# A change to a kernel

A Trainium2 kernel in raw Bass. Each change is traced through the code before it is run; then its result is given, and at the end why.

## The inputs

From the reference program:

~~~python
D_MODEL = 1024
BATCH = 1
SEQ = 256
DEPTH = 1
HEAD_DIM = 64
HEADS_PER_GROUP = 8
ATTN_GROUPS = ((128, 1), (512, 4), (2048, 16))
N_GROUPS = len(ATTN_GROUPS)
N_ATTN_HEADS = N_GROUPS * HEADS_PER_GROUP
ATTN_WIDTH = HEADS_PER_GROUP * HEAD_DIM
QKV_WIDTH = N_GROUPS * 3 * ATTN_WIDTH
BLOCK = 128
POOL_WINDOWS = (2, 4, 8, 16)
POOL_GROUPS = len(POOL_WINDOWS)
POOL_WIDTH = D_MODEL // 2
PGW = POOL_WIDTH // POOL_GROUPS
NUM_BUCKETS = 32
MAX_DISTANCE = 2048
EPS = 1e-6
SPLIT_SIZES = (QKV_WIDTH, ATTN_WIDTH, POOL_WIDTH, POOL_WIDTH, D_MODEL, D_MODEL)
SPLIT_POINTS = (QKV_WIDTH,
                QKV_WIDTH + ATTN_WIDTH,
                QKV_WIDTH + ATTN_WIDTH + POOL_WIDTH,
                QKV_WIDTH + ATTN_WIDTH + 2 * POOL_WIDTH,
                QKV_WIDTH + ATTN_WIDTH + 2 * POOL_WIDTH + D_MODEL)
IN_WIDTH = QKV_WIDTH + ATTN_WIDTH + 2 * POOL_WIDTH + 2 * D_MODEL
DEPTH_2 = 2
GRID_W = 64
CTX_LEN = 256
MIX_HALF = D_MODEL // 2
RET_HEADS = 4
def setup_inputs(seed=0):
    out = dict(first_inputs(seed))
    for name, value in second_inputs(seed + 1).items():
        if name != "x":
            out[name + "_2"] = value
    return out
def setup_inputs(seed=0):
    import zlib
    import numpy as np
    out = dict(_drawn_inputs(seed))
    spreads = {}
    factors = {'norm_g': 3.026,
     'b_ada': 8.0,
     'ev_gla_gk_b_2': 8.0,
     'ev_gla_norm_g_2': 28.425,
     'od_sink_2': 35.451}
    for name, (base, spread) in spreads.items():
        noise = np.random.default_rng([zlib.crc32(name.encode()), seed]).standard_normal(out[name].shape)
        drawn = base * np.exp(spread * noise) if base else spread * noise
        out[name] = __import__('jax').numpy.asarray(drawn.astype(out[name].dtype))
    for name, factor in factors.items():
        out[name] = (out[name] * factor).astype(out[name].dtype)
    return out
~~~

## The kernel

This version passes the check below. Parts that the changes do not touch are left out, as marked.

~~~python
import math
from contextlib import ExitStack
import numpy as np
import concourse.bass as bass
from concourse import mybir
P = 128
D = 1024
KT = D // P
S = 256
NT = S // P
HEADS, HD, GROUPS = 8, 64, 3
DILS = (1, 4, 16)
# ... lines 13 to 15 left out
RH, DK, DV = 4, 64, 128
RANK, TAU = 16, 16.0
CH = 64
QH, KVH, AHD = 16, 4, 64
ALPHA = (2.0 * 2) ** 0.25
EPS_RMS, EPS_LN = 1e-6, 1e-5
NEG = -1e30
UC = 256
W_IN, EV_IN = 8192, 3104
HI, LO, LEAD, GSP, GSA, GSB = 4, 6, 3, 8, 3, 2
# ... lines 26 to 33 left out
def constants():
    p = np.arange(P)
    parts, at, n = [], {}, 0
# ... lines 37 to 42 left out
        at[name] = (n, a.shape[1])
# ... lines 44 to 83 left out
class Count:
# ... lines 85 to 89 left out
    def at(self, back=0):
        return self.n - back
def build(nc, a, out, cst, at, keep, scratch):
# ... lines 93 to 95 left out
    with ctx:
        sems = {}
        def sem(name):
            if name not in sems:
                sems[name] = ctx.enter_context(nc.semaphore(name))
            return sems[name]
# ... lines 102 to 118 left out
        stat = sb("stat", [P, 64])
# ... lines 120 to 123 left out
        bank = [ctx.enter_context(nc.psum_tensor(f"bank{i}", [P, 512], f32)) for i in range(8)]
# ... lines 125 to 127 left out
        ident, anti = const("ident"), const("anti")
        xres = sb("xres", [P, NT, D])
# ... lines 130 to 179 left out
        T = 2 * S
# ... lines 181 to 209 left out
        with ExitStack() as e:
            Y = sb("Y", [P, 4, D], where=e)
            bns = sb("bns", [P, 4, 4, 6], where=e)
            bna = sb("bna", [P, 4, 8], where=e)
            with ExitStack() as e2:
# ... lines 215 to 220 left out
                gtmp = sb("gtmp", [P, T], where=e2)
            grow = {2: grow_ev[:, 0:1, :], 3: grow_ev[:, 1:2, :], 4: Y[:, 2:4, :], 5: Y[:, 0:2, :], 6: Y[:, 2:4, :]}
# ... lines 223 to 232 left out
            o_hi, o_lo = [flat(a_hi)[:, i * 2048:(i + 1) * 2048].rearrange("p (k n) -> p k n", k=KT) for i in range(2)]
# ... lines 234 to 238 left out
        R = [cres[:, i, :] for i in range(2)] + [xres[:, i, :] for i in range(2)]
# ... lines 240 to 246 left out
        def split_pair(u, n=KT * UC):
            return whi[u % HI][:, 0:n], wlo[u % LO][:, 0:n]
# ... lines 249 to 251 left out
        def add(w, c0, cols, banks, kt=KT, k0=0):
# ... lines 253 to 268 left out
        U_EV = len(units)
# ... lines 270 to 282 left out
        U_QKV = len(units)
# ... lines 284 to 288 left out
        U_OD = len(units)
        for c0 in range(0, D, UC):
            add(a["od_w_out_2"][0], c0, UC, 1)
        U_M1 = len(units)
# ... lines 293 to 297 left out
        before = [0]
# ... lines 299 to 333 left out
                   6: (before[U_EV + 12], before[U_EV + 12] + 1)}
        KV_OUT = 10
        U_Q = 88
        LOOP_Q = [[0, 1], [2, 3], [], [4, 5], [6, 7], [], [], []]
        LN_CALL = [0, 2, 4, 5]
        LN_T0 = [24, 32, 40, 48, 56]
# ... lines 340 to 346 stand in the diff
        def at_(v, r, per):
            return v if r is None else v + r * per
        PAIR0, PAIR1 = before[U_EV + 4], before[U_EVO]
        seen, slot = [0] * 4, []
        for t in range(before[-1]):
            i = t % 2 if 24 <= t < 32 else (t - before[U_QKV + 2]) % 2 if before[U_QKV + 2] <= t < before[U_OD] else t % 2 if PAIR0 <= t < PAIR1 and PAIR0 % 2 == 0 else t % 4 if t < PAIR0 else (t - PAIR1) % 4
            slot.append((i, seen[i]))
            seen[i] += 1
        def bk(t):
            return slot[t][0]
        def nth(t):
            return slot[t][1]
        def taken(eng, b):
            eng.wait_ge(free[bk(b)], nth(b) + 1)
        def normalised(eng, call, i):
            eng.wait_ge(ln_odd if i % 2 else ln_even, call + 1)
# ... lines 363 to 365 left out
        load_w, load_k, load_c, load_i, load_v, load_x, load_f = sem("load_w"), sem("load_k"), sem("load_c"), sem("load_i"), sem("load_v"), sem("load_x"), sem("load_f")
        raw_full = [sem(f"raw_full{i}") for i in range(LO)]
        graw_full = [sem(f"graw_full{i}") for i in range(GSA + GSB)]
        pre_full = [sem(f"pre_full{i}") for i in range(GSP)]
        sum_step, pattern = sem("sum_step"), sem("pattern")
        gemv_done, gemv_row, aff_done = sem("gemv_done"), sem("gemv_row"), sem("aff_done")
        hi_done, lo_done, tile_done = sem("hi_done"), sem("lo_done"), sem("tile_done")
        free = [sem(f"bank_free{i}") for i in range(4)]
        vsum, red_done, mod_done = sem("vsum"), sem("red_done"), sem("mod_done")
        filled = sem("filled")
        tr_full, tr_tmp, tr_hi, tr_lo = sem("tr_full"), sem("tr_tmp"), sem("tr_hi"), sem("tr_lo")
        vchain = sem("vector_chain")
        vec_t, vec_c, cvec_done = sem("vec_t"), sem("vec_c"), sem("cvec_done")
        line_mm, line_done, line_out, strip_full = sem("line_mm"), sem("line_done"), sem("line_out"), [sem("strip_full0"), sem("strip_full1")]
        sq_sum, root, x_scaled = sem("sq_sum"), sem("root"), sem("x_scaled")
        mz_part = sem("mz_part")
        pool_mm, pool_ev, mz_tmp = sem("pool_mm"), sem("pool_ev"), sem("mz_tmp")
        at_s, at_mx, at_p, at_t, at_pt, at_pv, at_z = [sem(n) for n in ("at_s", "at_mx", "at_p", "at_t", "at_pt", "at_pv", "at_z")]
        merged, merged_hi, merged_lo = sem("merged"), sem("merged_hi"), sem("merged_lo")
        za_t, at_high, at_low = sem("za_t"), sem("at_high"), sem("at_low")
        rowb, rowb_done = sem("rowb"), sem("rowb_done")
        x_new = sem("x_new")
        load_ctx, load_gk, load_th, load_ln, load_cr = [sem(n) for n in ("load_ctx", "load_gk", "load_th", "load_ln", "load_cr")]
        z_mm, la_done, lg_done = sem("z_mm"), sem("la_done"), sem("lg_done")
        bc_mm, ex_done, qk_done, kt_mm, kir_done, kv_mm, kv_done, s_mm, sc_done, sp_done, o_mm, ss_done, gy_done = \
            [sem(n) for n in ("bc_mm", "ex_done", "qk_done", "kt_mm", "kir_done", "kv_mm", "kv_done", "s_mm",
                              "sc_done", "sp_done", "o_mm", "ss_done", "gy_done")]
        achain, y_scaled = sem("act_chain"), sem("y_scaled")
        q_wide, k_wide, zeroed = sem("q_wide"), sem("k_wide"), sem("zeroed")
        ey_t, ey_hi, ey_lo = sem("ey_t"), sem("ey_hi"), sem("ey_lo")
        ln_var, ln_root, ln_inv, ln_even, ln_odd = [sem(n) for n in ("ln_var", "ln_root", "ln_inv", "ln_even", "ln_odd")]
        sq_done, hid_hi, hid_lo = sem("sq_done"), sem("hid_hi"), sem("hid_lo")
        out_done = sem("out_done")
        load_sk, kq_t, kq_hi, kq_ev, vhi_done = [sem(n) for n in ("load_sk", "kq_t", "kq_hi", "kq_ev", "vhi_done")]
        wa_s, wa_max, wa_exp, wa_rc, wa_n, wa_t, wa_hi, wa_lo, wa_pv, wa_oh, wa_o = [
            sem(n) for n in ("wa_s", "wa_max", "wa_exp", "wa_rc", "wa_n", "wa_t", "wa_hi", "wa_lo", "wa_pv", "wa_oh", "wa_o")]
        wa_sx = sem("wa_sx")
        PAIRS, L_BANK, TQ_BANK = QH // 2 * NT, ((4, 5), (2, 3)), (6, 7, 0, 1)
        def pair(n):
            return n // 4, (n // 2) % 2, 4 * (n // 4) + 2 * (n % 2)
        anti_done = sem("anti_done")
        parts = nc.dram_tensor("distance_parts", [HEADS, 2 * GROUPS * 384], f32r).ap()
# ... lines 408 to 433 left out
        def _(sp_):
# ... lines 435 to 437 left out
            def load(u):
                src, kt, cols, _ = units[u]
# ... lines 440 to 452 left out
            for d in range(2):
                cs = slice(d * RH * DK, (d + 1) * RH * DK)
# ... lines 455 to 557 left out
        def _(pe):
            def col_unit(u, hi, lo, T, b, part=(0, 9)):
                _, kt, cols, banks = units[u]
                wh, wl = [w.rearrange("p (k n) -> p k n", k=kt) for w in split_pair(u, kt * cols)]
                pe.wait_ge(lo_done, u + 1)
                per = 512 // T
# ... lines 564 to 574 left out
            def row_unit(u, hi, lo, tiles, b):
                _, kt, cols, banks = units[u]
                wh, wl = [w.rearrange("p (k n) -> p k n", k=kt) for w in split_pair(u, kt * cols)]
# ... lines 578 to 589 left out
            def col_half(u, c0, hi, lo, b, part=(0, 1), t0=None):
                wh, wl = [w.rearrange("p (k n) -> p k n", k=KT) for w in split_pair(u)]
# ... lines 592 to 603 left out
            def row_half(u, s, hi, lo, part=(0, 1), ready=None):
                b = place[u, s]
                wh, wl = [w.rearrange("p (k n) -> p k n", k=KT) for w in split_pair(u)]
                pe.wait_ge(lo_done, u + 1)
                pe.wait_ge(free[bk(b)], nth(b))
                for n in part:
                    o, ms = bank[bk(b)][:, n * UC:(n + 1) * UC], slice((2 * s + n) * P, (2 * s + n + 1) * P)
# ... lines 611 to 624 left out
            def turn_half(call, tiles):
                for i in tiles:
                    normalised(pe, call, i)
                turn_rows(Y[:, tiles[0]:tiles[0] + 2, :])
# ... lines 629 to 733 left out
            wh, wl = [w.rearrange("p (k n) -> p k n", k=KT) for w in split_pair(0)]
            for k in range(KT):
                pe.wait_ge(tr_lo, k + 1)
                for m in range(NT):
                    ms = slice(m * P, (m + 1) * P)
                    for j, (w, x) in enumerate(((wh, h_hi), (wl, h_hi), (wh, h_lo))):
                        mm = nc.tensor.matmul(bank[0][:, m * UC:(m + 1) * UC], x[:, k, ms], w[:, k, :],
                                              skip_group_check=True, start=(k == 0 and j == 0 and m == 0),
# ... lines 742 to 874 left out
            def low_rank(s):
                b = place[U_EV, s]
                wh, wl = [w.rearrange("p (k n) -> p k n", k=KT) for w in split_pair(U_EV, KT * 2 * RANK)]
# ... lines 878 to 1022 left out
            def evo_tile(j, ks):
                u, b = U_EVO + j, place[U_EVO + j, 0]
                wh, wl = [w.rearrange("p (k n) -> p k n", k=KT) for w in split_pair(u)]
                pe.wait_ge(lo_done, u + 1)
                for n in range(2):
                    for k in ks:
                        for i, (w, x) in enumerate(((wh, a_hi), (wh, a_lo), (wl, a_hi))):
                            mm = nc.tensor.matmul(bank[bk(b)][:, n * UC:(n + 1) * UC], x[:, k, n * P:(n + 1) * P], w[:, k, :],
                                                  start=(n == 0 and k == 4 and i == 0), stop=(k == 3 and i == 2),
                                                  skip_group_check=True)
                if 3 in ks:
                    mm.then_inc(tile_done, 1)
# ... lines 1035 to 1082 left out
            def mlp(u0, hi, lo, Tn, mh, ml, hid0, vecs, js, r, hid=None):
                def at(v, per):
                    return v + r * per
                per, tiles = 8 * Tn // 256, Tn // P
                ht = 4 * Tn // 256
                for j in js:
                    u, b = u0 + j, before[u0 + j]
                    wh, wl = [w.rearrange("p (k n) -> p k n", k=KT) for w in split_pair(u + 8 * r)]
# ... lines 1091 to 1096 stand in the diff
                            pe.wait_ge(free[bk(bt)], at(nth(bt), per // 4))
                        w = 512 // per_bank
                        o = bank[bk(bt)][:, (n % per_bank) * w:(n % per_bank + 1) * w]
                        if u + 8 * r == len(units) - 1 and n == 1:
                            o = bank[6][:, 0:w]
                        for k in range(KT):
                            if j == 4 and n == 0:
                                pe.wait_ge(hid_lo, at(hid0 + (hid[k] if hid else k * ht // KT + 1), ht))
                            if j < 4:
                                trio = [(wh[:, k, n * P:(n + 1) * P], hi[:, k, 0:Tn]), (wl[:, k, n * P:(n + 1) * P], hi[:, k, 0:Tn]),
                                        (wh[:, k, n * P:(n + 1) * P], lo[:, k, 0:Tn])]
                            else:
                                trio = [(mh[:, k, n * P:(n + 1) * P], wh[:, k, :]), (mh[:, k, n * P:(n + 1) * P], wl[:, k, :]),
                                        (ml[:, k, n * P:(n + 1) * P], wh[:, k, :])]
                            for i, (x, y) in enumerate(trio):
                                mm = nc.tensor.matmul(o, x, y, start=(k == 0 and i == 0), stop=(k == KT - 1 and i == 2))
                        if u + 8 * r == len(units) - 1:
                            mm.then_inc(last_half if n else tile_done, 1)
                        elif n % per_bank == per_bank - 1:
                            mm.then_inc(tile_done, 1)
                    if vecs and j in (2, 5):
                        loop_reduce(j, at)
            def loop_reduce(j, at):
                pe.wait_ge(vsum, at(8 * (j // 3 + 1), 16))
                pe.wait_ge(mod_done, at(22 + j // 3, 2))
# ... lines 1122 to 1125 left out
            M0_ARGS = (U_M0, a_hi, a_lo, T, m_hi, m_lo, 0, True)
            col_half(U_M0, 0, a_hi, a_lo, place[U_M0, 0], t0=LN_T0[0])
            col_half(U_M0 + 1, 0, a_hi, a_lo, place[U_M0 + 1, 0], part=(0,))
            turn_half(1, (2, 3))
            col_half(U_M0 + 1, 0, a_hi, a_lo, place[U_M0 + 1, 0], part=(1,))
            col_half(U_M0 + 2, 0, a_hi, a_lo, place[U_M0 + 2, 0])
            col_half(U_M0, S, a_hi, a_lo, place[U_M0, 1], t0=LN_T0[1])
            gate_rows((M0C + 40, M0 + 40), ROW_BANKS[4])
# ... lines 1134 to 1141 stand in the diff
            row_half(U_LAST, 0, m_hi, m_lo, ready=(hid_lo, lambda k: 24 + k + 1))
            row_half(U_LAST + 1, 0, m_hi, m_lo)
            loop_reduce(5, lambda v, per: v + 3 * per)
            row_half(U_LAST + 2, 0, m_hi, m_lo)
            row_half(U_LAST + 3, 0, m_hi, m_lo)
            second_half(U_LAST, 2, m_hi, m_lo, len(vblocks))
            def transpose_q(j):
                taken(pe, before[U_QKV + 2 + j])
# ... lines 1150 to 1155 left out
            def window_logits(n):
# ... lines 1157 to 1165 left out
                for e in range(2):
# ... lines 1167 to 1169 left out
                    nc.tensor.matmul(o[:, cut:cut + P], eye_r[:, :], edge_r[:, qt * P:(qt + 1) * P],
                                     start=False, stop=True, skip_group_check=True).then_inc(wa_s, 1)
# ... lines 1172 to 1218 left out
            for n in range(PAIRS + 4):
                if n < PAIRS:
                    window_logits(n)
                if n == 0:
                    row_unit(U_QKV + 5, a_hi, a_lo, range(NT, TILES), before[U_QKV + 5])
# ... lines 1224 to 1226 left out
                    pe.wait_ge(wa_exp, 2 * PAIRS)
                    gate_rows((M1 + 16,), ROW_BANKS[5])
                if n >= 4:
                    window_values(n - 4)
                if 2 <= n < PAIRS + 2:
# ... lines 1232 to 1241 stand in the diff
            for r in (1, 2, 3):
                mlp(*M1_ARGS, range(8), r)
        @block_.scalar
        def _(act):
            def split_hi(u):
                if u >= len(units):
                    return
                _, kt, cols, _b = units[u]
                act.wait_ge(raw_full[u % LO], 16 * (u // LO + 1))
                if u >= HI:
                    act.wait_ge(tile_done, freed[u - HI])
                nc.scalar.activation(split_pair(u, kt * cols)[0], landing(u, kt * cols), ACT.Copy).then_inc(hi_done, 1)
            def take(b):
                act.wait_ge(tile_done, b + 1)
                return bank[bk(b)]
# ... lines 1257 to 1270 left out
            for m in range(NT):
                nc.scalar.activation(flat(za), xres[:, m, :], ACT.Square, accum_out=stat[:, m:m + 1]).then_inc(sq_sum, 1)
                act.wait_ge(sq_sum, m + 1)
            act.wait_ge(vec_c, 3)
            nc.scalar.activation(stat[:, 2:4], stat[:, 0:2], ACT.Sqrt, bias=stat[:, 40:41], scale=1.0 / D).then_inc(root, 1)
# ... lines 1276 to 1291 left out
            act.wait_ge(tr_full, KT)
            act.wait_ge(aff_done, 1)
            for k in range(KT):
                if k >= 4:
                    act.wait_ge(tr_lo, k - 3)
                nc.scalar.activation(tr4[k % 4], X_BANK[k][:, (k % 2) * S:(k % 2 + 1) * S], ACT.Identity,
                                     bias=mod[:, k:k + 1], scale=aff[:, 0, k:k + 1]).then_inc(tr_tmp, 1)
            split_hi(1)
            split_hi(2)
            for u in range(U_GATES):
# ... lines 1302 to 1307 left out
                src = take(b)[:, :].rearrange("p (m n) -> p m n", m=2)
# ... lines 1309 to 1336 left out
            for n, (h2, qt) in enumerate(steps):
                W = P * (qt + 1)
                for e in range(2):
# ... lines 1340 to 1343 left out
                    last = nc.scalar.activation(prob[e][:, 0:(3 - qt) * W], bank[A_BANK[e][0]][:, 0:(3 - qt) * W], ACT.Exp,
                                                bias=stat[:, c + 2:c + 3], accum_out=stat[:, c + 4:c + 5])
                    if qt:
                        last = nc.scalar.activation(prob[e][:, 2 * W:3 * W], bank[A_BANK[e][1]][:, 0:W], ACT.Exp,
                                                    bias=stat[:, c + 2:c + 3], accum_out=stat[:, c + 5:c + 6])
# ... lines 1349 to 1366 left out
            def affine_rows(t0, c0, scale, shift):
# ... lines 1368 to 1370 left out
                for k in range(KT):
# ... lines 1372 to 1374 left out
                    nc.scalar.activation(trh[k % 4], bank[4 + k // 2][:, (k % 2) * S:(k % 2 + 1) * S], ACT.Identity,
                                         bias=shift(k), scale=scale(k)).then_inc(tr_tmp, 1)
# ... lines 1377 to 1391 left out
            link = Count()
# ... lines 1393 to 1400 left out
            def queries(s):
                b = place[U_EV + 1, s]
                src = take(b)[:, :].rearrange("p (n t) -> p n t", n=2)
# ... lines 1404 to 1501 left out
            def head_roots(g):
                cs = slice(4 - 4 * g, 8 - 4 * g)
# ... lines 1504 to 1589 left out
                                         bank[((4, 5), (6, 4))[s][i]][:, :].rearrange("p (k t) -> p k t", k=2), ACT.Copy).then_inc(ey_hi, 1)
            gemv_take(20)
            gemv_take(21)
            def norm_part(call, y0, r0):
                act.wait_ge(ln_var, call + 1)
                nc.scalar.activation(bna[:, y0:y0 + 2, 2], bna[:, y0:y0 + 2, 1], ACT.Sqrt, bias=stat[:, 41:42]).then_inc(ln_root, 1)
# ... lines 1596 to 1601 stand in the diff
                affine_rows(LN_T0[call], c0, lambda k: aff[:, g, k:k + 1], lambda k: aff[:, g + 1, k:k + 1])
            def second_half(call, nxt):
                norm_part(call, 0, 0)
                split_hi(nxt)
                split_hi(nxt + 1)
                affine_half(call, 0)
                split_hi(nxt + 2)
                split_hi(nxt + 3)
                norm_part(call + 1, 2, 2)
            def hidden(bt, t, dst, src):
                act.wait_ge(tile_done, bt + 1)
                nc.scalar.activation(rel_[:, :], bank[bk(bt)][:, :], ACT.Relu).then_inc(free[bk(bt)], 1)
                act.wait_ge(sq_done, t + 1)
                nc.scalar.activation(dst, src, ACT.Copy).then_inc(hid_hi, 1)
# ... lines 1616 to 1623 left out
            act.wait_ge(res_done, 3)
            take_rows(4)
            for j in range(3):
                if j:
                    split_hi(U_M0 + j + LEAD)
                hidden_half(j, 1, 3 + j)
            split_hi(U_M0 + 3 + LEAD)
            for i in range(2):
                hidden(before[U_M0 + 3] + i, 6 + i, m_hi[:, 6 + i, :], sq_[:, :])
            for j in range(4, 8):
                split_hi(U_M0 + j + LEAD)
            def mlp(u0, Tn, mh, hid0, r, lead=8):
                def at(v, per):
                    return v + r * per
                per = 8 * Tn // 256
# ... lines 1639 to 1645 stand in the diff
                    if j == 0:
                        act.wait_ge(tile_done, at(before[u0], per))
                    for i in range(tn):
                        bt, t = before[u0 + j] + i, tn * j + i
                        act.wait_ge(tile_done, at(bt + 1, per))
# ... lines 1651 to 1656 stand in the diff
            second_half(2, U_QKV)
            def take_transposed(n):
                act.wait_ge(kq_t, n + 1)
                src = bank[4 + n if n < KVH else TQ_BANK[n - KVH]][:, :]
                if n < KVH:
                    nc.scalar.activation(k_hi[:, n, :], src, ACT.Copy).then_inc(kq_hi, 1)
                else:
                    j = n - KVH
                    for half in range(2):
                        hs = slice(64 * half, 64 * half + 64)
                        last = nc.scalar.activation(q_both[hs, 4 * j + half:4 * j + 4:2, :],
                                                    src[hs, :].rearrange("p (a b) -> p a b", a=2), ACT.Copy, scale=AHD ** -0.5)
# ... lines 1669 to 1673 left out
            src = take(b)[:, :].rearrange("p (m h n) -> p m h n", m=2, h=KVH)
# ... lines 1675 to 1677 left out
            last.then_inc(free[bk(b)], 1)
            affine_half(3, S)
            value_rows(0)
            split_hi(U_QKV + 1 + LEAD)
            value_rows(1)
            nc.scalar.activation(eye_r[:, :], ident, ACT.Copy)
            nc.scalar.activation(edge_r[:, :], const("edge"), ACT.Copy)
            for u in range(U_QKV + 2, U_OD):
                split_hi(u + LEAD)
                j = u - U_QKV
                if j == 2:
                    for n in range(KVH):
                        take_transposed(n)
# ... lines 1691 to 1696 stand in the diff
                if n >= 2:
                    act.wait_ge(wa_t, 2 * n - 2)
                for e in range(2):
                    nc.scalar.activation(prob1[2 * (n % 2) + e][:, 0:T], bank[L_BANK[n % 2][e]][:, :], ACT.Exp, bias=w[:, 1, e:e + 1],
                                         accum_out=w[:, 2, e:e + 1]).then_inc(wa_exp, 1)
                nc.scalar.activation(w[:, 4, :], w[:, 3, :], ACT.Exp).then_inc(wa_sx, 1)
# ... lines 1703 to 1723 left out
                    take_transposed(5 + n)
                if n >= 6 and n % 2 == 0:
                    window_out((n - 6) // 2)
                if n == PAIRS + 3:
                    take_rows(5)
# ... lines 1729 to 1742 stand in the diff
            def link(ins):
                ins.then_inc(vchain, 1)
                chain.up()
                dve.wait_ge(vchain, chain.at())
            def split_lo(u):
                if u >= len(units):
                    return
                _, kt, cols, _b = units[u]
                n = kt * cols
                dve.wait_ge(hi_done, u + 1)
                nc.vector.tensor_tensor(split_pair(u, n)[1], landing(u, n), bf(whi[u % HI], n), ALU.subtract).then_inc(lo_done, 1)
            def take(b):
                dve.wait_ge(tile_done, b + 1)
                return bank[bk(b)]
# ... lines 1757 to 1774 left out
            nc.vector.tensor_copy(stat[:, 42:43], stat[:, 40:41]).then_inc(vec_c, 2)
# ... lines 1776 to 1786 left out
            def first_low(k):
                dve.wait_ge(tr_hi, k + 1)
                nc.vector.tensor_tensor(h_lo[:, k, :], tr4[k % 4], h_hi[:, k, :].bitcast(f32), ALU.subtract).then_inc(tr_lo, 1)
# ... lines 1790 to 1797 left out
            for g in range(GROUPS):
                dve.wait_ge(line_mm, g + 1)
                link(nc.vector.tensor_copy(line[:, 0, g, :], LINE_BANK[g][0:HEADS, 0:384]))
                nc.vector.tensor_tensor(line[:, 1, g, :], LINE_BANK[g][0:HEADS, 0:384], line[:, 0, g, :].bitcast(f32),
                                        ALU.subtract).then_inc(line_done, 1)
# ... lines 1803 to 1934 left out
            for u in range(36, 40):
                split_lo(u + LEAD)
                b, j = before[u], u - 36
                cs = slice(j * UC, (j + 1) * UC)
                v = take(b)[:, :].rearrange("p (m n) -> p m n", m=2)
                ins = nc.vector.tensor_tensor(tmpa[:, :, cs], v, spread(grow_a[:, cs], [[0, 2], [1, UC]]), ALU.mult)
# ... lines 1941 to 1951 left out
            def keys(s):
                b = place[U_EV + 2, s]
                src = take(b)[:, :].rearrange("p (n t) -> p n t", n=2)
# ... lines 1955 to 2027 left out
            def unit_scale(g, tiles):
                cs = slice(4 - 4 * g, 8 - 4 * g)
# ... lines 2030 to 2032 left out
            def unit_norm(g):
                cs = slice(4 - 4 * g, 8 - 4 * g)
# ... lines 2035 to 2111 left out
            for s in range(2):
                for i in range(2):
                    dve.wait_ge(ey_hi, 5 + 2 * s + i)
                    cs = slice(s * S, (s + 1) * S)
# ... lines 2116 to 2131 left out
            def gated_stats(b, g, dst, j, y0, alpha=None):
                cs = slice(j * UC, (j + 1) * UC)
                take(b)
                dve.wait_ge(vchain, add_gated(b, nth(b) + 1, g, dst, cs, gtmp, alpha))
                for m in range(2):
                    last = nc.vector.bn_stats(bns[:, y0 + m, j, :], dst[:, m, cs])
                if j == 3:
                    link(last)
            def finish_norm(call, y0, r0):
                for i in range(y0, y0 + 2):
                    last = nc.vector.bn_aggr(bna[:, i, 0:2], bns[:, i, :, :])
                last.then_inc(ln_var, 1)
                dve.wait_ge(ln_root, call + 1)
                link(nc.vector.reciprocal(bna[:, y0:y0 + 2, 3], bna[:, y0:y0 + 2, 2]))
                nc.vector.scalar_tensor_tensor(out=bna[:, y0:y0 + 2, 4], in0=bna[:, y0:y0 + 2, 0], scalar=-1.0,
                                               in1=bna[:, y0:y0 + 2, 3], op0=ALU.mult, op1=ALU.mult).then_inc(ln_inv, 1)
                nc.vector.tensor_scalar(Y[:, y0, :], R[r0], bna[:, y0, 0:1], bna[:, y0, 3:4], ALU.subtract, ALU.mult)\
                    .then_inc(ln_even, 1)
# ... lines 2150 to 2159 left out
            def residual(k, i):
                dve.wait_ge(load_ln, 32 * (k + 1))
                normalised(dve, LN_CALL[k] + (i // 2 if k < 2 else 0), i)
                dst, alpha = R[i if k < 2 else i + 2], (ALPHA, 1.0)[k % 2]
                link(nc.vector.scalar_tensor_tensor(out=dst, in0=Y[:, i, :], scalar=alpha, in1=lrow[:, 0, :],
                                                    op0=ALU.mult, op1=ALU.mult))
                nc.vector.scalar_tensor_tensor(out=dst, in0=lrow[:, 1, :], scalar=alpha, in1=dst,
                                               op0=ALU.mult, op1=ALU.add).then_inc(res_done, 1)
# ... lines 2168 to 2192 left out
            def hidden(bt, t, ml, mh):
                dve.wait_ge(free[bk(bt)], nth(bt) + 1)
                if t:
                    dve.wait_ge(hid_lo, t)
                nc.vector.tensor_tensor(sq_[:, :], rel_[:, :], rel_[:, :], ALU.mult).then_inc(sq_done, 1)
                dve.wait_ge(hid_hi, t + 1)
                src = sq_[:, :] if len(ml.shape) == 2 else sq_[:, :].rearrange("p (m n) -> p m n", m=2)
                nc.vector.tensor_tensor(ml, src, mh.bitcast(f32), ALU.subtract).then_inc(hid_lo, 1)
            def hidden_half(j, s, t):
                hidden(place[U_M0 + j, s], t, *[m[:, 2 * j:2 * j + 2, s * S:(s + 1) * S] for m in (m_lo, m_hi)])
            def loop_quarters(j, at, r):
                for i in LOOP_Q[j]:
                    qq = U_Q + i
                    s_, v_ = gfull(qq)
                    dve.wait_ge(s_, at(v_, 16 * 8 // GSB))
                    for kk in range(2):
                        kt = (i % 4) * 2 + kk
                        if kt == 0:
                            nc.vector.tensor_scalar(acc[:, :], vslot(qq)[:, kk, :], cvec[:, 1, kt:kt + 1],
                                                    None, ALU.mult).then_inc(vsum, 1)
                            continue
                        dve.wait_ge(vsum, at(2 * i + kk, 16))
                        nc.vector.scalar_tensor_tensor(
                            out=acc[:, :], in0=vslot(qq)[:, kk, :], scalar=cvec[:, 1, kt:kt + 1],
                            in1=acc[:, :], op0=ALU.mult, op1=ALU.add).then_inc(vsum, 1)
            def take_loop_mod(n, at, r):
                dve.wait_ge(red_done, at(n + 1, 2))
                o = 4 * (n - 22) if r is None else r * 8 + 4 * (n - 22)
# ... lines 2221 to 2240 stand in the diff
                    nc.vector.scalar_tensor_tensor(out=xres[:, m, hs], in0=xres[:, m, hs], scalar=bna[:, m, 3:4], in1=lrow[:, 1, hs],
                                                   op0=ALU.mult, op1=ALU.add).then_inc(res_done, 1)
            def mlp(u0, Tn, mh, ml, hid0, vecs, r, lead=8, js=range(8), stats=False):
                def at(v, per):
                    return v + r * per
                per = 8 * Tn // 256
# ... lines 2247 to 2253 stand in the diff
                    if vecs:
                        loop_quarters(j, at, r)
                    if vecs and j == 6:
                        take_loop_mod(23, at, r)
                    if j == 4:
                        dve.wait_ge(res_done, RES[1] if tn == 2 else RES[3])
                        dve.wait_ge(rowb_done, 4 if tn == 2 else 6)
                    for i in range(tn):
                        bt, t = before[u0 + j] + i, tn * j + i
                        if j < 4:
                            dve.wait_ge(free[bk(bt)], at(nth(bt) + 1, per // 4))
                            if t or hid0:
                                dve.wait_ge(hid_lo, at(hid0 + t, ht))
                            nc.vector.tensor_tensor(sq_[:, :], rel_[:, :], rel_[:, :], ALU.mult).then_inc(sq_done, 1)
                            dve.wait_ge(hid_hi, at(hid0 + t + 1, ht))
# ... lines 2269 to 2274 stand in the diff
                        elif stats:
                            gated_stats(before[u0] + r * per + per // 2 + j - 4, grow[6][:, 0], xres, j - 4, 0)
                        else:
                            dve.wait_ge(tile_done, at(bt + 1, per))
                            add_gated(bt, at(nth(bt) + 1, per // 4), grow[4 if tn == 2 else 6][:, i],
                                      (cres, xres)[i] if tn == 2 else xres, slice((j - 4) * UC, (j - 3) * UC), trB[bt % 2])
            first = lambda v, per: v
# ... lines 2282 to 2299 left out
            M0_ARGS = (U_M0, T, m_hi, m_lo, 0, True)
# ... lines 2301 to 2315 left out
            def rotate(src, m, dst):
                heads = lambda v: spread(v, [[AHD, 4], [AHD // 2, 2], [1, AHD // 4]])
                q4 = AHD // 4
                cs, sn = [spread(const(n)[:, m * 2 * q4:(m + 1) * 2 * q4], [[0, 4], [q4, 2], [1, q4]]) for n in ("cos", "sin")]
# ... lines 2320 to 2327 left out
            def low_transposed(n):
                dve.wait_ge(kq_hi, n + 1)
                src = bank[4 + n if n < KVH else TQ_BANK[n - KVH]][:, :]
                if n < KVH:
                    nc.vector.tensor_tensor(k_lo[:, n, :], src, k_hi[:, n, :].bitcast(f32), ALU.subtract).then_inc(kq_ev, 1)
# ... lines 2333 to 2341 left out
            def low_values(s):
                dve.wait_ge(vhi_done, s + 1)
                b = place[U_QKV + 1, s]
                nc.vector.tensor_tensor(v_lo[:, 2 * s:2 * s + 2, :], bank[bk(b)][:, :].rearrange("p (m n) -> p m n", m=2),
                                        v_hi[:, 2 * s:2 * s + 2, :].bitcast(f32), ALU.subtract).then_inc(free[bk(b)], 1)
# ... lines 2347 to 2351 left out
            src = take(b)
# ... lines 2353 to 2359 left out
            last.then_inc(free[bk(b)], 1)
            split_lo(U_QKV + 1 + LEAD)
            low_values(1)
            dve.wait_ge(res_done, RES[2])
            def query_rows(j):
                b = before[U_QKV + 2 + j]
                src = take(b)
# ... lines 2367 to 2370 left out
                last.then_inc(free[bk(b)], 1)
# ... lines 2372 to 2383 left out
            def window_sum(n):
# ... lines 2385 to 2387 left out
                nc.vector.reciprocal(w[:, 6, :], w[:, 5, :]).then_inc(wa_rc, 1)
            def window_low(n):
                for e in range(2):
                    dve.wait_ge(wa_hi, 2 * n + e + 1)
                    nc.vector.tensor_tensor(pT_lo[:, :, 2 * (n % 2) + e, :], bank[6 + e][:, :].rearrange("p (b q) -> p b q", b=4),
                                            pT_hi[:, :, 2 * (n % 2) + e, :].bitcast(f32), ALU.subtract).then_inc(wa_lo, 1)
            def window_out(g):
                kv_, qt = g // 2, g % 2
                dve.wait_ge(wa_oh, g + 1)
                for half in range(2):
                    w = (slice(64 * half, 64 * half + 64), slice(2 * kv_, 2 * kv_ + 2), slice(qt * P, (qt + 1) * P))
                    last = nc.vector.tensor_tensor(
                        o_lo[w], bank[g % 2][0:AHD, :].rearrange("p (a b q) -> p a b q", a=2, b=2)[:, :, half, :],
                        o_hi[w].bitcast(f32), ALU.subtract)
                last.then_inc(wa_o, 1)
            dve.wait_ge(load_sk, 16)
            link(nc.vector.tensor_scalar(nsink, sink, -1.0, None, ALU.mult))
            for j in range(3):
                split_lo(U_QKV + 2 + j + LEAD)
                query_rows(j)
                if j == 0:
                    for n in range(KVH):
# ... lines 2410 to 2421 stand in the diff
                    window_sum(n - 1)
                if n in (1, 2):
                    low_transposed(5 + n)
                if n >= 6 and n % 2 == 0:
                    window_out((n - 6) // 2)
            dve.wait_ge(rowb_done, 5)
# ... lines 2428 to 2435 stand in the diff
            M1_ARGS = (U_M1, S, *half_m, 32, False)
            for r in range(3):
                mlp(*M1_ARGS, r)
            mlp(*M1_ARGS, 3, lead=8 - LEAD, stats=True)
INS = ["x", "c", "norm_g", "w_ada", "b_ada", "w_in", "pool_w", "pool_scale", "w_attn_br", "w_pool_br", "w_out",
# ... lines 2441 to 2443 left out
def kernel(**inputs):
# ... lines 2445 to 2452 left out
    table, at, keep = constants()
# ... lines 2454 to 2460 left out
~~~

## The check

Each version is built for the chip and then run in the instruction-level simulator with its race detector on. The run must end, and the outputs must be finite and agree with the reference within bounds. A version can fail by a data race, a semaphore race, a deadlock, NaN or inf, wrong values, a read of memory that it has not written, or a refusal by the build. The simulator fills memory that was never written with NaN and refuses most reads of bytes that still belong to an earlier tile. The race detector takes semaphore waits and drains, with what follows from them, as order. Queue order serves between TensorE's matmuls and transposes, except in the row-tile case below; on another engine it does not order a compute instruction's write after an earlier compute instruction's read, whatever the distance. It also counts as data races, when nothing orders them, two engines on one PSUM bank and 32-partition quadrant, reads included; two matmuls from different row tiles of one tiling mode into one bank and quadrant; and two Pool instructions in which different Q7 cores both read or both write the same 16 partitions, the cores being counted from each operand's start partition. A wait on an engine's compute instruction covers its earlier compute instructions. Most reads of SBUF or PSUM bytes last written under another tensor's name are refused, padding included.

## Change 1, to the kernel above

~~~diff
--- before.py
+++ after.py
@@ -340,7 +340,7 @@
         EV_T0 = (8, 16)
         LN_AFF = [0, 2, 4, 6, 0]
         HID_FIRST = [4, 4, 5, 5, 6, 6, 7, 8]
-        res_done, last_half = sem("res_done"), sem("last_half")
+        res_done, last_half, od_half = sem("res_done"), sem("last_half"), sem("od_half")
         RES = [0, 4, 6, 8, 12]
         ROW_BANKS = {2: (0, 1), 3: (0, 1), 4: (4, 5, 6, 7), 5: (4, 5), 6: (6, 7)}
         TILES = 4
@@ -1091,6 +1091,20 @@
                     pe.wait_ge(lo_done, u + 8 * r + 1)
                     n_out = 2 if j < 4 else tiles
                     per_bank = 512 // Tn if j < 4 else 2
+                    if j == 4 and Tn == S:
+                        pe.wait_ge(free[bk(b)], at(nth(b), per // 4))
+                        for ks in (range(6), range(6, KT)):
+                            for n in range(tiles):
+                                ms = slice(n * P, (n + 1) * P)
+                                for k in ks:
+                                    if n == 0:
+                                        pe.wait_ge(hid_lo, at(hid0 + k * ht // KT + 1, ht))
+                                    for i, (x, y) in enumerate(((mh[:, k, ms], wh[:, k, :]), (mh[:, k, ms], wl[:, k, :]),
+                                                                (ml[:, k, ms], wh[:, k, :]))):
+                                        mm = nc.tensor.matmul(bank[bk(b)][:, n * UC:(n + 1) * UC], x, y, skip_group_check=True,
+                                                              start=(n + k + i == 0), stop=(k == KT - 1 and i == 2))
+                        mm.then_inc(tile_done, 1)
+                        continue
                     for n in range(n_out):
                         bt = b + n // per_bank
                         if n % per_bank == 0:
@@ -1134,8 +1148,9 @@
             col_half(U_M0 + 1, S, a_hi, a_lo, place[U_M0 + 1, 1])
             col_half(U_M0 + 2, S, a_hi, a_lo, place[U_M0 + 2, 1])
             pe.wait_ge(rowb_done, 4)
+            mlp(*M0_ARGS, (3,), 0)
             loop_reduce(2, lambda v, per: v)
-            mlp(*M0_ARGS, range(3, 8), 0, hid=HID_FIRST)
+            mlp(*M0_ARGS, range(4, 8), 0, hid=HID_FIRST)
             for r in (1, 2):
                 mlp(*M0_ARGS, range(8), r)
             mlp(*M0_ARGS, range(4), 3)
@@ -1232,10 +1247,26 @@
                     window_turn(n - 2)
             gate_rows((M1 + 40,), ROW_BANKS[6])
             pe.wait_ge(wa_o, PAIRS // 2)
-            for u in range(U_OD, U_M1):
+            for u in range(U_OD, U_M1 - 1):
                 row_unit(u, o_hi, o_lo, range(NT), before[u])
+            wh, wl = [w.rearrange("p (k n) -> p k n", k=KT) for w in split_pair(U_M1 - 1)]
+            b = before[U_M1 - 1]
+            pe.wait_ge(lo_done, U_M1)
+            pe.wait_ge(free[bk(b)], nth(b))
             pe.wait_ge(rowb_done, 6)
-            turn_half(4, (0, 1))
+            for m, o in enumerate((bank[7], bank[bk(b)])):
+                for k in range(KT):
+                    for j, (w, x) in enumerate(((wh, o_hi), (wh, o_lo), (wl, o_hi))):
+                        mm = nc.tensor.matmul(o[:, 0:UC], x[:, k, m * P:(m + 1) * P], w[:, k, :],
+                                              start=(k == 0 and j == 0), stop=(k == KT - 1 and j == 2))
+                mm.then_inc(tile_done if m else od_half, 1)
+            for m in range(NT):
+                normalised(pe, 4, m)
+                for k in range(KT):
+                    mm = nc.tensor.transpose(bank[4 + k // 2][:, (k % 2) * S + m * P:(k % 2) * S + (m + 1) * P],
+                                             Y[:, m, k * P:(k + 1) * P], ident)
+                    if m:
+                        mm.then_inc(tr_full, 1)
             col_half(U_M1, 0, a_hi, a_lo, before[U_M1], t0=LN_T0[4])
             M1_ARGS = (U_M1, a_hi, a_lo, S, *half_m, 32, False)
             mlp(*M1_ARGS, range(1, 8), 0)
@@ -1596,6 +1627,10 @@
                 act.wait_ge(ln_inv, call + 1)
                 nc.scalar.activation(Y[:, y0 + 1, :], R[r0 + 1], ACT.Identity, bias=bna[:, y0 + 1, 4:5],
                                      scale=bna[:, y0 + 1, 3:4]).then_inc(ln_odd, 1)
+            def tile_roots(after):
+                for m in range(NT):
+                    act.wait_ge(ln_var, after + m + 1)
+                    nc.scalar.activation(bna[:, m:m + 1, 2], bna[:, m:m + 1, 1], ACT.Sqrt, bias=stat[:, 41:42]).then_inc(ln_root, 1)
             def affine_half(call, c0):
                 g = LN_AFF[call]
                 act.wait_ge(aff_done, 3 + LN_CALL.index(call - call % 2))
@@ -1639,7 +1674,7 @@
                 ht = 4 * Tn // 256
                 for j in range(8):
                     tn = Tn // 256
-                    if j < lead:
+                    if j < lead and (j >= 4 or tn == 2):
                         split_hi(u0 + 8 * r + j + LEAD)
                     if j >= 4:
                         continue
@@ -1651,6 +1686,8 @@
                         nc.scalar.activation(rel_[:, :], bank[bk(bt)][:, :], ACT.Relu).then_inc(free[bk(bt)], 1)
                         act.wait_ge(sq_done, at(hid0 + t + 1, ht))
                         nc.scalar.activation(flat(mh)[:, 512 * t:512 * t + 512], sq_[:, :], ACT.Copy).then_inc(hid_hi, 1)
+                    if j < lead and tn == 1:
+                        split_hi(u0 + 8 * r + j + LEAD)
             for r in (1, 2):
                 mlp(U_M0, T, m_hi, 0, r)
             mlp(U_M0, T, m_hi, 0, 3, lead=5)
@@ -1691,6 +1728,7 @@
                 elif j < 5:
                     take_transposed(KVH + j - 3)
             act.wait_ge(load_sk, 16)
+            nc.scalar.activation(stat[:, 61:62], stat[:, 41:42], ACT.Exp)
             def window_exp(n):
                 h0, w = pair(n)[2], wst[:, n % 2, :, :]
                 act.wait_ge(wa_max, n + 1)
@@ -1729,14 +1767,12 @@
             take_rows(6)
             for u in range(U_OD, U_M1):
                 split_hi(u + LEAD)
-            norm_part(4, 0, 2)
+            tile_roots(4)
             affine_half(4, 0)
             for r in range(3):
                 mlp(U_M1, S, half_m[0], 32, r)
             mlp(U_M1, S, half_m[0], 32, 3, lead=8 - LEAD)
-            for m in range(NT):
-                act.wait_ge(ln_var, 6 + m)
-                nc.scalar.activation(bna[:, m:m + 1, 2], bna[:, m:m + 1, 1], ACT.Sqrt, bias=stat[:, 41:42]).then_inc(ln_root, 1)
+            tile_roots(6)
         @block_.vector
         def _(dve):
             chain = Count()
@@ -2221,20 +2257,27 @@
                 c = [M1 + 16, 72 + 16]
                 nc.vector.tensor_tensor(mod[:, bass.ds(o + c[0], 4)], bank[7][:, 0:4], biasT[:, bass.ds(o + c[1], 4)], ALU.add)\
                     .then_inc(mod_done, 1)
+            def tile_stats(src, g, m, alpha, b=None):
+                cs, ms = slice(3 * UC, 4 * UC), slice(m * UC, (m + 1) * UC)
+                first = nc.vector.tensor_tensor(gtmp[:, ms], src, g[:, cs], ALU.mult)
+                if b is None:
+                    link(first)
+                else:
+                    first.then_inc(free[bk(b)], 1)
+                    taken(dve, b)
+                link(nc.vector.scalar_tensor_tensor(out=xres[:, m, cs], in0=xres[:, m, cs], scalar=alpha, in1=gtmp[:, ms],
+                                                    op0=ALU.mult, op1=ALU.add))
+                link(nc.vector.bn_stats(bns[:, m, 3, :], xres[:, m, cs]))
+                nc.vector.bn_aggr(bna[:, m, 0:2], bns[:, m, :, :]).then_inc(ln_var, 1)
             def last_rows(b, m):
-                cs, ms = slice(3 * UC, 4 * UC), slice(m * UC, (m + 1) * UC)
                 if m:
                     dve.wait_ge(last_half, 1)
-                src = bank[6][:, 0:UC] if m else take(b)[:, 0:UC]
-                link(nc.vector.tensor_tensor(gtmp[:, ms], src, grow[6][:, 0, cs], ALU.mult))
-                link(nc.vector.tensor_tensor(xres[:, m, cs], xres[:, m, cs], gtmp[:, ms], ALU.add))
-                link(nc.vector.bn_stats(bns[:, m, 3, :], xres[:, m, cs]))
-                nc.vector.bn_aggr(bna[:, m, 0:2], bns[:, m, :, :]).then_inc(ln_var, 1)
-                dve.wait_ge(ln_var, 6 + m)
+                tile_stats(bank[6][:, 0:UC] if m else take(b)[:, 0:UC], grow[6][:, 0], m, 1.0)
+                dve.wait_ge(ln_var, 7 + m)
                 dve.wait_ge(load_ln, 32 * 4)
                 link(nc.vector.scalar_tensor_tensor(out=xres[:, m, :], in0=xres[:, m, :], scalar=bna[:, m, 0:1], in1=lrow[:, 0, :],
                                                     op0=ALU.subtract, op1=ALU.mult))
-                dve.wait_ge(ln_root, 6 + m)
+                dve.wait_ge(ln_root, 7 + m)
                 link(nc.vector.reciprocal(bna[:, m:m + 1, 3], bna[:, m:m + 1, 2]))
                 for half in range(2):
                     hs = slice(512 * half, 512 * half + 512)
@@ -2247,7 +2290,7 @@
                 ht = 4 * Tn // 256
                 tn = Tn // 256
                 for j in js:
-                    if j < lead:
+                    if j < lead and (j >= 4 or tn == 2):
                         split_lo(u0 + 8 * r + j + LEAD)
                     if vecs and j == 3:
                         take_loop_mod(22, at, r)
@@ -2269,6 +2312,8 @@
                             fs = slice(512 * t, 512 * t + 512)
                             nc.vector.tensor_tensor(flat(ml)[:, fs], sq_[:, :], flat(mh)[:, fs].bitcast(f32), ALU.subtract)\
                                 .then_inc(hid_lo, 1)
+                            if j < lead and tn == 1:
+                                split_lo(u0 + 8 * r + j + LEAD)
                         elif stats and j == 7:
                             for m in range(NT):
                                 last_rows(bt + r * per, m)
@@ -2410,12 +2455,13 @@
                         low_transposed(n)
                 else:
                     low_transposed(KVH + j - 1)
-            split_lo(U_QKV + 5 + LEAD)
             for n in range(PAIRS + 5):
                 if 3 <= n < PAIRS + 3:
                     window_low(n - 3)
                 if n < PAIRS:
                     window_max(n)
+                if n == 0:
+                    split_lo(U_QKV + 5 + LEAD)
                 if n == 0:
                     query_rows(3)
                 if 1 <= n <= PAIRS:
@@ -2428,8 +2474,18 @@
             affine(4, 2, M1 + 24, M1 + 32).then_inc(aff_done, 1)
             for u in range(U_OD, U_M1):
                 split_lo(u + LEAD)
-                gated_stats(before[u], grow[5][:, 0], xres, u - U_OD, 0, ALPHA)
-            finish_norm(4, 0, 2)
+                if u < U_M1 - 1:
+                    gated_stats(before[u], grow[5][:, 0], xres, u - U_OD, 0, ALPHA)
+            for m in range(NT):
+                if m == 0:
+                    dve.wait_ge(od_half, 1)
+                b = before[U_M1 - 1]
+                tile_stats((take(b) if m else bank[7])[:, 0:UC], grow[5][:, 0], m, ALPHA, b if m else None)
+            for m, finished in enumerate((ln_even, ln_odd)):
+                dve.wait_ge(ln_root, 5 + m)
+                link(nc.vector.reciprocal(bna[:, m:m + 1, 3], bna[:, m:m + 1, 2]))
+                nc.vector.tensor_scalar(Y[:, m, :], xres[:, m, :], bna[:, m, 0:1], bna[:, m, 3:4], ALU.subtract, ALU.mult)\
+                    .then_inc(finished, 1)
             low_half(4, 0)
             residual(2, 0)
             residual(2, 1)
~~~

### Trace

1. Hunks in order.
- Semaphore `od_half` is added.
- PE `mlp`: a branch for `j == 4 and Tn == S` splits k into 0–5 and 6–7 over both row tiles, in one bank.
- PE M0: `j == 3` now precedes `loop_reduce(2, ...)`.
- PE: unit U_M1-1 becomes two matmul groups, in bank 7 and in `bank[bk(b)]`, followed by per-tile transposes into banks 4–7.
- ACT: `tile_roots` is added. `split_hi` moves after the hidden tile when tn is 1. An Exp into `stat[:, 61:62]` is added. `norm_part(4, 0, 2)` becomes `tile_roots(4)`, and the last roots become `tile_roots(6)`.
- DVE: `tile_stats` is factored out and the `last_rows` counts rise by one. `split_lo` moves in the same way, and one `split_lo` moves behind `window_max(0)`. `finish_norm(4, 0, 2)` becomes a per-tile normalisation that writes both Y tiles.

2. PE j == 4, r = 0. Here Tn = 256, tiles = 2, per = 8, ht = 4, hid0 = 32. The wait is `hid_lo >= 32 + k*4//8 + 1`: 33 for k = 0,1, then 35 for k = 4,5 and 36 for k = 6,7. Hidden tile t writes flat columns 512t to 512t+511, which are k = 2t and 2t+1, so each wait covers its reads. The n = 1 pass runs after the n = 0 pass over the same ks, so its operands are already ready. At r = 3 the wait adds 12, as in the old formula.

3. Do two interleaved sums in one bank lose data? `start=(n + k + i == 0)` is true once only. The Trainium skill's PSUM page says such a start clears the bits of the whole bank over the written quadrants, and that later matmuls overwrite where the bit is clear and add where it is set. All 128 partitions are written, and the n = 1 columns are disjoint from n = 0's. n = 1, k = 0, i = 0 therefore overwrites, and both sums stay intact across the two ks ranges. `tile_done` rises once, as `n % per_bank == per_bank - 1` gave it. The `continue` skips the `vecs` tail, and `vecs` is False in M1_ARGS.

4. M0 j = 3 before `loop_reduce`: can DVE block first? DVE at j == 3 waits in `take_loop_mod(22, ...)` for the reduction. PE must first finish the j = 3 matmuls, which need lo_done of unit U_M0+3 and free banks. Frees come from ACT's Relu for j = 0..2, whose DVE partners precede j = 3. The split of U_M0+3 is three units ahead. Nothing in PE's j = 3 needs DVE's j = 3, so no cycle forms. `acc` is refilled by `LOOP_Q[3]` only after that same DVE wait on `red_done`.

5. The new U_M1-1 unit: who still uses bank 7? ROW_BANKS[6] is (6, 7). PE waits `rowb_done` 6 before either group, and ACT's `take_rows(6)` precedes ACT's splits, so that wait is reachable. The window reads of banks 6 and 7 are behind `wa_o`. The other bank has its own `free[bk(b)]` wait and is one of 0–3. DVE reads bank 7 after `od_half` while PE fills the other bank: no shared bank. DVE reads `take(b)` only after `tile_done`, raised on the last matmul.

6. Transposes into banks 4–7 while DVE still reads 7? Tile 0 waits ln_even 5, incremented after both `tile_stats` calls, so both PSUM reads are over. ACT could read bank 4 while tile 1's next k is written there, since k = 0 and 1 share it. All m = 0 transposes come first; then tr_full rises 8 times in k order, so the count means what LN_T0's step of 8 needs. The exact waits of `affine_rows` are left out. Nothing printed makes a given tr_full value arrive with less of a bank complete than k-ordered counting requires.

7. Aliases. `o_hi` and `o_lo` lie in `a_hi`, which `affine_half(4, 0)` rewrites. Its tr_full waits are on PE instructions issued after every od matmul, so those reads are covered. `grow[5]` is `Y[:, 0:2, :]`: both `tile_stats` read `Y[:, 0, 768:1024]`, and the write of `Y[:, 0, :]` stands in the following loop. Between them the link in `tile_stats` and the link on the reciprocal put the reads first. Had normalisation of tile 0 stood between the two calls, the gate would be lost; it does not.

8. `tile_stats` on DVE. The product writes `gtmp[:, 0:256]` for m = 0 and 256:512 for m = 1. For m = 0 `link(first)` orders the next read; for m = 1 `taken(dve, b)` waits for the free increment that `first` carries. That is one free increment for this tile, matching nth. The xres update and `bn_stats` are linked before `bn_aggr`. Chunks 0–2 of `bns`, not linked alone, are earlier than a linked instruction. Only one input is in PSUM. The alpha is ALPHA here and 1.0 in `last_rows`, which keeps the earlier plain add.

9. Norm counts. Calls 0–3 leave ln_var and ln_root at 4. The od tiles raise ln_var to 5 and 6; `tile_roots(4)` waits 5 and 6 and raises ln_root to 5 and 6; DVE waits `5 + m`. The final tiles give 7 and 8, `tile_roots(6)` waits 7 and 8, and `last_rows` waits `7 + m` on both. ACT no longer waits ln_inv for this call, and the printed code has no later ln_inv wait.

10. ln_odd was ACT's and its fifth increment is now DVE's. Can a wait for 5 be met by different increments? DVE's increment follows its ln_root 6 wait, which covers all earlier ACT instructions, hence ACT's fourth ln_odd. The value 5 has one origin. PE and `residual(2, 1)` both wait for that 5. The write of `Y[:, 1, :]` reads bna[1] columns 0 and 3, behind ln_root 6 and a link.

11. Split moves. In M1, `split_lo` of unit j+3 writes the low slot last used by unit j-1. It now follows hidden j, whose free wait implies that unit j's matmuls, and so unit j-1's, are complete. At j = 0, r = 0 the slot belongs to U_M1-1, closed by DVE's `take(b)`. At j = 4 the split stays at the top, after hidden 3. PE needs j+3 only later, and hidden j depends on neither split, so no deadlock. r = 3 with lead 5 gives j = 0..4 once each.

12. `split_lo(U_QKV+8)` after `window_max(0)`: PE's first logits and the U_QKV+5 row unit need lower units, already split. The slot's prior user, U_QKV+4, was taken in `query_rows(2)`.

13. The Exp into column 61 reads the epsilon column that earlier `norm_part` calls use. Column 61 is inside [P, 64]; other users of it, if any, are in lines left out. No printed line reads or writes it.

14. Weighing: no fault was found. The riskiest access is DVE's write of `Y[:, 0, :]` over the gate row, closed by the loop order and links, and next the bank 7 reuse, closed by `pe.wait_ge(rowb_done, 6)` and the ln_even 5 wait. The remaining doubt lies in the hidden tr_full waits and column 61. The forecast is a pass.

Verdict before the run: it passes the check (chance of passing: 83 in 100).

### Result

The version passed the check. It also gave the right result on a Trainium2 chip.

## Why change 1 passed

A near version deadlocked:

~~~text
DeadlockException: Deadlock detected!
simulate(): machine quiescent with 42 timeline(s) still parked — deadlock:
  core 0 I-12782: parked on SemWait { wait: SyncWait { sync_type: semaphore, id: 136, ant_name: Some("tile_done"), wait_mode: sem_ge_imm, wait_value: Some(158), wait_reg: None }, receive_overhead_ns: 8 }
  core 0 I-15302: parked on SemWait { wait: SyncWait { sync_type: semaphore, id: 140, ant_name: Some("bank_free3"), wait_mode: sem_ge_imm, wait_value: Some(32), wait_reg: None }, receive_overhead_ns: 11 }
[cut]
~~~

From that version to this one:

~~~diff
--- before.py
+++ after.py
@@ -2258,7 +2258,12 @@
                 nc.vector.tensor_tensor(mod[:, bass.ds(o + c[0], 4)], bank[7][:, 0:4], biasT[:, bass.ds(o + c[1], 4)], ALU.add)\
                     .then_inc(mod_done, 1)
-            def tile_stats(src, g, m, alpha):
+            def tile_stats(src, g, m, alpha, b=None):
                 cs, ms = slice(3 * UC, 4 * UC), slice(m * UC, (m + 1) * UC)
-                link(nc.vector.tensor_tensor(gtmp[:, ms], src, g[:, cs], ALU.mult))
+                first = nc.vector.tensor_tensor(gtmp[:, ms], src, g[:, cs], ALU.mult)
+                if b is None:
+                    link(first)
+                else:
+                    first.then_inc(free[bk(b)], 1)
+                    taken(dve, b)
                 link(nc.vector.scalar_tensor_tensor(out=xres[:, m, cs], in0=xres[:, m, cs], scalar=alpha, in1=gtmp[:, ms],
                                                     op0=ALU.mult, op1=ALU.add))
@@ -2475,5 +2480,6 @@
                 if m == 0:
                     dve.wait_ge(od_half, 1)
-                tile_stats((take(before[U_M1 - 1]) if m else bank[7])[:, 0:UC], grow[5][:, 0], m, ALPHA)
+                b = before[U_M1 - 1]
+                tile_stats((take(b) if m else bank[7])[:, 0:UC], grow[5][:, 0], m, ALPHA, b if m else None)
             for m, finished in enumerate((ln_even, ln_odd)):
                 dve.wait_ge(ln_root, 5 + m)
~~~

The delicate place is the last output-projection unit, which now bypasses `gated_stats`. In this unit and in the MLP units after it, PE reuses a counted bank only after `pe.wait_ge(free[bk(b)], nth(b))`, and `nth` counts every earlier tile planned in that bank. So each consumed tile must raise that bank's semaphore once if a later wait counts it; this rule comes from the code.

`tile_stats` takes over this duty with `first.then_inc(free[bk(b)], 1)`, on the instruction that reads the bank. `taken(dve, b)` then waits for `nth(b) + 1`, so the same increment also orders the following read of `gtmp`. For m = 0 the source is bank 7, outside the four counted banks, so `b` is `None` and the chain link serves.

The near version linked both products to `vchain` and raised no bank semaphore for `before[U_M1 - 1]`. Its message shows one timeline parked on `bank_free3` at 32 and another on `tile_done` at 158. Likely PE waited to reuse that bank one increment short, and a consumer waited for the tile PE could not start. The message names neither engine, but the lines that differ add exactly this increment and its wait. The PE branch still waits `free` before that unit, so only the release was missing. This version also ran correctly on a chip.

The trace in hindsight. The forecast was right. Step 8 decided it: "one free increment for this tile, matching nth" is the line the near version lacked, although step 14 ranked other accesses as riskier.

Step 11 is false in "the low slot last used by unit j-1", and in "At j = 0, r = 0 the slot belongs to U_M1-1". `LO` is 6, so unit j+3 shares its low slot with j-3, and at j = 0 with U_M1-3; j-1 shares the high slot, as `HI` is 4. Step 12's "The slot's prior user, U_QKV+4" is likewise U_QKV+2 for the low slot. Both closures still hold, since those users are older.

Steps 4, 6 and 13 leaned on left-out lines; the pass settles the `tr_full` and column 61 doubts for this version.

To carry over. When a tile's consumer is rewritten outside the helper that used to release its bank, check that the new path raises that bank's free semaphore exactly once, since every later wait on it counts all earlier tiles.
